# A change to a kernel

A Trainium2 kernel in raw Bass. Each change is traced through the code before it is run; then its result is given, and at the end why.

## The inputs

From the reference program:

~~~python
D_MODEL = 1024
BATCH = 1
SEQ = 512
DEPTH = 2
GRID_W = 64
CTX_LEN = 256
N_MIXERS = 4
N_PER_TYPE = tuple(len(range(m, DEPTH, N_MIXERS)) for m in range(N_MIXERS))
NORM_EPS = 1e-6
CHUNK = 64
HG_DK = 128
HG_HEADS = D_MODEL // HG_DK
HG_DV = D_MODEL // HG_HEADS
HG_WIDTH = HG_HEADS * HG_DK
AT_HD = 64
AT_HEADS = D_MODEL // AT_HD
AT_KV_HEADS = AT_HEADS // 4
AT_GROUP = AT_HEADS // AT_KV_HEADS
AT_Q_DIM = AT_HEADS * AT_HD
AT_KV_DIM = AT_KV_HEADS * AT_HD
AT_QKV_DIM = AT_Q_DIM + 2 * AT_KV_DIM
AT_WINDOW = 128
AT_BLOCK = 128
ROPE_BASE = 10000.0
AXIS_DIM = AT_HD // 2
RT_DK = 256
RT_HEADS = D_MODEL // RT_DK
RT_DV = 2 * RT_DK
RT_QK_DIM = RT_HEADS * RT_DK
RT_V_DIM = RT_HEADS * RT_DV
RT_IN_DIM = 2 * RT_QK_DIM + 2 * RT_V_DIM
RW_HEAD = 64
RW_HEADS = D_MODEL // RW_HEAD
RW_DECAY_LORA = max(32, int(round(1.8 * D_MODEL ** 0.5 / 32)) * 32)
RW_AAA_LORA = max(32, int(round(1.8 * D_MODEL ** 0.5 / 32)) * 32)
RW_GN_EPS = 64e-5
D_FF = 2816
F32 = jnp.float32
~~~

## The kernel

This version passes the check below. Parts that the changes do not touch are left out, as marked.

~~~python
from contextlib import ExitStack
import concourse.bass as bass
from concourse import mybir
F32 = mybir.dt.float32
F32R = mybir.dt.float32r
BF16 = mybir.dt.bfloat16
U8 = mybir.dt.uint8
ALU = mybir.AluOpType
ACT = mybir.ActivationFunctionType
AX = mybir.AxisListType
P = 128
D = 1024
KC = D // P
CTX, LAT = 256, 512
TOK = CTX + LAT
NCH = TOK // P
CCH = CTX // P
# ... lines 18 to 20 left out
HEADS = 8
# ... lines 22 to 24 left out
AT_SCALE = 64 ** -0.5
# ... lines 26 to 28 left out
PC0, PL0, PE0 = 512 - CTX, 512, 512 + LAT
HG0, HG1 = 128, 128 + TOK
HG_HALVES = [(slice(HG0, 512), slice(0, 384)), (slice(512, HG1), slice(384, TOK))]
T_HG, T_HGO = 0, 5 * HEADS
T_FF0 = T_HGO + KC
FF_TILES = 2 * FC + len(GROUPS) * KC
T_AT = T_FF0 + FF_TILES
# ... lines 36 to 40 left out
ADA_ORDER = (0, 2, 1, 3)
# ... lines 42 to 51 left out
class Tally:
    def __init__(self, base=0):
        self.n = base
    def add(self, n=1):
        self.n += n
        return self
    def now(self, back=0):
        return self.n - back
    def some(self, back=0):
        return self.n - back > 0
    def times(self, m, plus):
        return m * self.n + plus
    def half(self, back=0, unit=1):
        return unit * ((self.n - back + 1) // 2)
def trunk(nc, small_in, x_in, ada_in, w_in, ident_in, masks_in, rope_in, rot_in, tri_in, out):
    ctx = ExitStack()
    with ctx:
        def sb(name, shape, dt=F32, scope=ctx):
            return scope.enter_context(nc.sbuf_tensor(name, shape, dt))
# ... lines 71 to 76 stand in the diff
        with ExitStack() as s:
# ... lines 78 to 83 stand in the diff
        ones = sb("ones", [P, 1])
        eps_t = sb("eps_t", [P, 1])
        sqrt_set = sb("sqrt_set", [P, 1])
        masks = sb("masks", [P, LEVELS + 1, P], U8)
        small = sb("small", [P, NSMALL])
        sig_c = sb("sig_c", [P, KC, 2])
        silu_w = sb("silu_w", [P, KC, 32])
# ... lines 91 to 93 left out
        lbt = sb("lbt", [P, 4, HEADS])
        oml = sb("oml", [P, HEADS])
        lbv = sb("lbv", [P, HEADS])
        std6 = sb("std6", [P, NCH])
        rstd6 = sb("rstd6", [P, NCH])
        cw = [sb(f"cw{i}", [P, 10]) for i in range(2)]
        def part(name):
            a, b = SMALL[name]
            return small[:, a:b]
# ... lines 103 to 107 left out
        bqkv = part("bqkv")
# ... lines 109 to 112 left out
        with ExitStack() as s:
# ... lines 114 to 122 left out
            SF = sb("SF", [P, NCH - 1, P], F32, s)
            SB = sb("SB", [P, NCH - 1, P], F32, s)
            KL = [sb(f"KL{i}", [P, TOK], F32, s) for i in range(2)]
        with ExitStack() as s:
            GH = sb("GH", [P, max(GROUPS), TOK], F32R, s)
            GL = sb("GL", [P, max(GROUPS), TOK], F32R, s)
            UW = (GRID_H + 2) * (GRID_W + 2)
            UP = [sb(f"UP{i}", [P, UW + CTX + 2], F32, s) for i in range(2)]
# ... lines 131 to 154 stand in the diff
        MB = ctx.enter_context(nc.psum_tensor("MB", [P, 1024], F32))
        LAT_SLOTS = [t[:, a:a + LAT] for t in (SLOT[0], SLOT[1], MA) for a in (0, 512)]
        NS = len(LAT_SLOTS)
        mask_stage = Y[:, 6:8, :].rearrange("p c t -> p (c t)")[:, 0:(LEVELS + 1) * P]
        SQ = [Y[:, 0, :], Y[:, 1, :]]
        SSQ = Y[:, 2, :]
        NT = [Y[:, 3, :], Y[:, 4, :]]
        small_in_done, rope_done = sem("small_in_done"), sem("rope_done")
        x_in_done = [sem(f"x_in_done{i}") for i in range(4)]
        ident_in_done, masks_in_done = sem("ident_in_done"), sem("masks_in_done")
        ada0_in = [sem(f"ada0_in{i}") for i in range(2 * ADA_FIRST)]
        ada0_used = sem("ada0_used")
        w_in_done = [sem(f"w_in_done{i}") for i in range(NB)]
        piece_in = [sem(f"piece_in{i}") for i in range(4)]
        w_hi_done, w_split = sem("w_hi_done"), sem("w_split")
        tile_done = sem("tile_done")
        evacuated = [sem(f"evacuated{i}") for i in range(2)]
        slot_free = [sem(f"slot_free{i}") for i in range(NS)]
        pair_used = sem("pair_used")
        sig_ready, silu_ready, lb_shifted = sem("sig_ready"), sem("silu_ready"), sem("lb_shifted")
        fold_ready = sem("fold_ready")
        ada_copied, ada_turned, ada_ready = sem("ada_copied"), sem("ada_turned"), sem("ada_ready")
        sq_ready, sq_added = sem("sq_ready"), sem("sq_added")
        ss_ready, std_ready = sem("ss_ready"), sem("std_ready")
        rstd_ready, rstd_spread = sem("rstd_ready"), sem("rstd_spread")
        normed, hi_ready, lo_ready = sem("normed"), sem("hi_ready"), sem("lo_ready")
        dve_step = sem("dve_step")
        gate_sig = sem("gate_sig")
        level_ready, scores_done, scores_read = sem("level_ready"), sem("scores_done"), sem("scores_read")
        keys_ready, keys_mixed = sem("keys_ready"), sem("keys_mixed")
        v_turned, v_ready = sem("v_turned"), sem("v_ready")
        kq_final, k_turned, kt_ready = sem("kq_final"), sem("k_turned"), sem("kt_ready")
        kv_done, states_ready = sem("kv_done"), sem("states_ready")
        early_hi, early_lo = sem("early_hi"), sem("early_lo")
# ... lines 189 to 200 stand in the diff
        def of_level(t, at, tokens, s):
            whole = t[:, :, :]
            return bass.AP(whole.tensor, whole.offset + at, [list(whole.ap[0]), [2 * s, tokens // (2 * s)], [TOK + s, 2], [1, s]])
        def half(t, plane, s, which):
            return t[:, plane, :].rearrange("p (n two s) -> p n two s", two=2, s=s)[:, :, which, :]
        def total(t, plane, s, which):
            return half(t, plane, s, which)[:, :, 0:1]
        def spread_totals(t, plane, s, which):
            return total(t, plane, s, which).to_broadcast([P, TOK // (2 * s), s])
        def padded(u):
            return u[:, 0:UW].rearrange("p (h w) -> p h w", w=GRID_W + 2), u[:, UW:]
# ... lines 212 to 218 stand in the diff
        def pieces_after():
            after, n, t = {}, 4 * ADA_FIRST, 5
            for h in range(HEADS - 1):
                after[t + 1], after[t + 2] = 2, 2
                t += 5
            after[t + 1], after[t + 2] = 2, 2
            t = T_FF0 + 4
            for g, chunks in enumerate(GROUPS):
                for j in range(2 * chunks - 4 * (g == 0)):
                    after[t + j] = 1
                t += 2 * chunks - 4 * (g == 0)
# ... lines 230 to 238 left out
        def _(sp):
            sp.dma_start(small[:, :], small_in).then_inc(small_in_done, 16)
            sp.dma_start(ident[:, :], ident_in).then_inc(ident_in_done, 16)
            for i in range(4):
                sp.dma_start(X[:, 2 * i:2 * i + 2, :], x_in[:, 2 * i:2 * i + 2, :]).then_inc(x_in_done[i], 16)
            for g in range(ADA_FIRST):
                at = 4 * ADA_ORDER[g]
                for k in (0, 2):
                    dst = AR0[:, k:k + 2, :, :] if g == 0 else AD0[:, 4 * g - 4 + k:4 * g - 2 + k, :, :]
                    sp.dma_start(dst, ada_in[at + k:at + k + 2].rearrange("n p (f o) -> p n f o", f=2)).then_inc(ada0_in[2 * g + k // 2], 16)
# ... lines 249 to 253 left out
            def load_piece(n):
# ... lines 255 to 257 left out
                sp.dma_start(AR[i % 4][:, :, :], ada_in[n].rearrange("p (f o) -> p f o", f=2)).then_inc(piece_in[i % 4], 16)
            for t in range(2, TILES):
                if t >= NB:
                    sp.wait_ge(tile_done, t - NB + 1)
# ... lines 262 to 265 left out
                if t == T_AT + 2:
                    for s in range(2):
                        sp.wait_ge(evacuated[s], T_AT // 2)
                    sp.dma_start(rope[:, :, :], rope_in).then_inc(rope_done, 16)
                    sp.dma_start(rotm[:, :], rot_in).then_inc(rope_done, 16)
                    sp.dma_start(tri[:, :, :], tri_in).then_inc(rope_done, 16)
            for c in range(KC):
                sp.wait_ge(out_scaled, c + 1)
                sp.dma_start(out[:, c, :], Y[:, c, CTX:TOK]).then_inc(out_sent, 16)
            sp.wait_ge(out_sent, 16 * KC)
        @block.gpsimd
        def _(pool):
            def split_heads():
                pool.wait_ge(tile_done, T_HGO)
                for h in range(HEADS - 1):
                    pool.wait_ge(y_ready, h + 1)
                    pool.tensor_scalar(HH[:, h, :], Y[:, h, :], 1.0, 0.0, ALU.mult, ALU.add).then_inc(early_hi, 1)
# ... lines 283 to 288 stand in the diff
            turn = nc.tensor.transpose
            tile, rows, pieces, stats, sums, parts = Tally(), Tally(), Tally(), Tally(), Tally(), Tally()
            def chunk(c):
                return slice(PC0 + c * P, PC0 + (c + 1) * P)
            def begin_tile(s):
                assert tile.now() % 2 == s
                tile.add()
                pe.wait_ge(w_split, tile.now())
                if tile.some(2):
                    pe.wait_ge(evacuated[s], tile.half(2))
            def products(s, half, k, hi, lo, kn=KC, hg=False):
                po, to = HG_HALVES[half] if hg else spans(TOK)[half][:2]
                w = tile.now(1) if (tile.now(1)) % 2 == s else tile.now(2)
                mm(SLOT[s][:, po], WH[w % NB][:, k, :], hi[:, k, to], start=(k == 0), stop=False)
                mm(SLOT[s][:, po], WH[w % NB][:, k, :], lo[:, k, to], start=False, stop=False)
                last = mm(SLOT[s][:, po], WL[w % NB][:, k, :], hi[:, k, to], start=False, stop=(k == kn - 1))
                if half == 1 and k == kn - 1:
                    last.then_inc(tile_done, 1)
            def both_halves(s, k, hi, lo, kn=KC):
# ... lines 308 to 311 left out
                if k == kn - 1:
                    last.then_inc(tile_done, 1)
            def half_tile(s, half, hi, lo, kn=KC, hg=False):
                for k in range(kn):
                    products(s, half, k, hi, lo, kn, hg)
            def first_tiles(tokens, tokens1=None, hg=False):
                for s in range(2):
                    begin_tile(s)
                done = parts.now()
                parts.add(KC)
                for k in range(KC):
                    pe.wait_ge(lo_ready, done + k + 1)
                    for s in range(2):
                        for half in range(2) if (tokens, tokens1 or tokens)[s] == TOK else (1,):
                            products(s, half, k, HH, HL, hg=hg)
            def full_tile(s, tokens, hi, lo, kn=KC, hg=False):
                begin_tile(s)
                if tokens == TOK and not hg:
                    for k in range(kn):
                        both_halves(s, k, hi, lo, kn)
                    return
                if tokens == TOK:
                    half_tile(s, 0, hi, lo, kn, hg)
                half_tile(s, 1, hi, lo, kn, hg)
            def third_tile(tokens, hg=False):
                begin_tile(0)
                for k in range(KC):
                    if tokens == TOK and not hg:
                        both_halves(0, k, HH, HL)
                    else:
                        for half in range(2) if tokens == TOK else (1,):
                            products(0, half, k, HH, HL, hg=hg)
# ... lines 344 to 402 left out
            def ada_first(g):
                for k in (0, 2):
                    pe.wait_ge(ada0_in[2 * g + k // 2], 16)
                    src = AR0[:, k:k + 2, :, :] if g == 0 else AD0[:, 4 * g - 4 + k:4 * g - 2 + k, :, :]
# ... lines 407 to 538 left out
            for s in range(2):
                pe.wait_ge(evacuated[s], T_HGO // 2)
# ... lines 541 to 548 left out
            pe.wait_ge(lo_ready, parts.now())
# ... lines 550 to 552 left out
            def feed_forward():
                gated.add(2)
                for g, n in enumerate(GROUPS):
# ... lines 556 to 559 left out
                    ada_tiles(n // 2 - (g == 0), TOK, HH, HL)
                    gated.add(n)
                    begin_tile(0)
                    for k in range(n):
                        if k in (0, n - 1):
                            pe.wait_ge(g_lo, gated.now(k == 0))
                        for half in range(2):
                            products(0, half, k, GH, GL, n)
                    full_tile(1, TOK, GH, GL, n)
                    if g < 2:
                        ada_tiles(1, TOK, GH, GL, n)
                        more_tiles(1, TOK, GH, GL, n)
                    else:
                        more_tiles(KC // 2 - 1, TOK, GH, GL, n)
# ... lines 574 to 655 stand in the diff
            lat = Tally()
            def lat_begin():
                tile.add()
                pe.wait_ge(w_split, tile.now())
                f = lat.now()
                lat.add()
# ... lines 662 to 664 left out
            def lat_products(opened, k, kn, hi, lo):
                f, w = opened
                dst, t = LAT_SLOTS[f % NS], slice(CTX, TOK)
                mm(dst, WH[w % NB][:, k, :], hi[:, k, t], start=(k == 0), stop=False)
                mm(dst, WH[w % NB][:, k, :], lo[:, k, t], start=False, stop=False)
                last = mm(dst, WL[w % NB][:, k, :], hi[:, k, t], start=False, stop=(k == kn - 1))
                if k == kn - 1:
                    last.then_inc(tile_done, 1)
# ... lines 673 to 705 left out
        def _(act):
            go = nc.scalar.activation
# ... lines 708 to 710 left out
            def split_high(last):
                while high.now() <= min(last, TILES - 1):
                    t = high.now()
                    act.wait_ge(w_in_done[t % NB], 16 * (t // NB + 1))
                    go(WH[t % NB][:, :, :], WR[t % NB][:, :, :], ACT.Copy).then_inc(w_hi_done, 1)
                    high.add()
            def next_tile():
                split_high(tile.now() + AHEAD)
                tile.add()
                act.wait_ge(tile_done, tile.now())
            act.wait_ge(small_in_done, 16)
            go(sig_c[:, :, :], c_in, ACT.Sigmoid).then_inc(sig_ready, 1)
            act.wait_ge(lb_shifted, 1)
            go(lbt[:, 0:3, :], lbt[:, 0:3, :], ACT.Exp).then_inc(sig_ready, 1)
# ... lines 725 to 876 left out
            act.wait_ge(y_ready, HEADS)
            mixer_hi(TOK, HEADS - 1)
            tile.add(KC)
            def feed_forward(tokens):
                freed.add(2)
                def body(i, adds):
                    for b in range(2):
# ... lines 884 to 888 left out
                        lat, cx = padded(UP[b])
# ... lines 890 to 893 left out
                        go(ACC[b][:, t0:TOK], SLOT[0][:, PE0 - tokens:PE0], ACT.Identity, scale=cw[b][:, 4:5], bias=cw[b][:, 9:10]).then_inc(evacuated[0], 1)
# ... lines 895 to 899 left out
                        go(ACC[b][:, t0:TOK], ACC[b][:, t0:TOK], ACT.Gelu).then_inc(gelu_done, 1)
                        act.wait_ge(evacuated[1], tile.half())
                        go(GH[:, i * 2 + b:i * 2 + b + 1, t0:TOK].rearrange("p o t -> p (o t)"), ACC[b][:, t0:TOK], ACT.Copy).then_inc(g_hi, 1)
# ... lines 903 to 911 left out
            def lat_feed_forward():
                freed.add(2)
                lat = Tally()
                def spread_out(b):
                    split_high(tile.now() + AHEAD)
                    tile.add()
                    act.wait_ge(tile_done, tile.now())
# ... lines 919 to 924 left out
                    grid, _ = padded(UP[b])
                    go(grid[:, 1:1 + GRID_H, 1:1 + GRID_W], u.rearrange("p (h w) -> p h w", w=GRID_W), ACT.Copy)
                    go(ACC[b][:, CTX:TOK], u, ACT.Identity, scale=cw[b][:, 4:5], bias=cw[b][:, 9:10]).then_inc(slot_free[f % NS], 1)
                    lat.add(2)
                    tile.add()
                def gate_chunk(i, b, back):
                    f = lat.now(1 + 2 * back)
                    act.wait_ge(conv_done, conv_n.now(back))
                    go(ACC[b][:, CTX:TOK], ACC[b][:, CTX:TOK], ACT.Gelu).then_inc(gelu_done, 1)
                    act.wait_ge(slot_free[f % NS], f // NS + 1)
                    go(GH[:, i, CTX:TOK], ACC[b][:, CTX:TOK], ACT.Copy).then_inc(g_hi, 1)
                for g, n in enumerate(GROUPS):
# ... lines 937 to 942 left out
                    lat.add(KC)
                    if g < len(GROUPS) - 1:
                        skip_tiles(KC)
                    else:
                        tile.add(KC)
            conv_n, freed = Tally(), Tally()
# ... lines 949 to 1002 stand in the diff
            lat_feed_forward()
            norm_act(LAT, None, TILES - KC, ring=FF_TILES - KC)
        @block.vector
        def _(dve):
            tt, ts, stt, cp = nc.vector.tensor_tensor, nc.vector.tensor_scalar, nc.vector.scalar_tensor_tensor, nc.vector.tensor_copy
            tile, steps, rows, stats = Tally(), Tally(), Tally(), Tally()
            squares, added, his, spreads = Tally(), Tally(), Tally(), Tally()
            low = Tally()
            def split_low(last):
                while low.now() <= min(last, TILES - 1):
                    t = low.now()
                    dve.wait_ge(w_hi_done, t + 1)
                    tt(WL[t % NB][:, :, :], WR[t % NB][:, :, :], WH[t % NB][:, :, :].bitcast(F32), ALU.subtract).then_inc(w_split, 1)
                    low.add()
            def mark(ins):
                steps.add()
                ins.then_inc(dve_step, 1)
            def settle():
                dve.wait_ge(dve_step, steps.now())
            def link(ins):
                mark(ins)
                settle()
# ... lines 1025 to 1036 left out
            tt(silu_w[:, :, 0:2], c_in, sig_c[:, :, :], ALU.mult).then_inc(silu_ready, 1)
# ... lines 1038 to 1047 left out
            def add_square(c, tokens):
# ... lines 1049 to 1055 left out
                tt(SSQ[:, t], SQ[0][:, t] if c == 1 else SSQ[:, t], SQ[c % 2][:, t], ALU.add).then_inc(sq_added, 1)
            def token_rstd(first):
                stats.add()
                dve.wait_ge(std_ready, stats.now())
                nc.vector.reciprocal(rstd6[:, first:NCH], std6[:, first:NCH]).then_inc(rstd_ready, 1)
# ... lines 1061 to 1063 left out
            tt(fold[:, :], fold[:, :], ident[:, 96:98], ALU.add).then_inc(fold_ready, 1)
# ... lines 1065 to 1246 left out
            def head_step(b, parity, h, j0, tail=True, project=True):
                forget(b, parity, h)
                first = tile.now()
# ... lines 1250 to 1291 left out
            def feed_forward(tokens):
# ... lines 1293 to 1297 left out
                def body(i, adds, col=None):
                    for b in range(2):
# ... lines 1300 to 1304 left out
                        lat, cx = padded(UP[b])
# ... lines 1306 to 1328 left out
                        tt(GL[:, i * 2 + b:i * 2 + b + 1, t0:TOK].rearrange("p o t -> p (o t)"), ACC[b][:, t0:TOK],
                           GH[:, i * 2 + b:i * 2 + b + 1, t0:TOK].rearrange("p o t -> p (o t)").bitcast(F32), ALU.subtract).then_inc(g_lo, 1)
# ... lines 1331 to 1344 left out
            def lat_feed_forward():
                lat = Tally()
                for b in range(2):
                    nc.vector.memset(UP[b][:, :], 0.0).then_inc(g_lo, 1)
                def gate_mult(b, back):
                    f = lat.now(1 + 2 * back)
                    dve.wait_ge(gelu_done, conv_n.now(back))
                    dve.wait_ge(tile_done, tile.now(2 * back))
                    tt(ACC[b][:, CTX:TOK], ACC[b][:, CTX:TOK], LAT_SLOTS[f % NS], ALU.mult).then_inc(slot_free[f % NS], 1)
                def gate_low(i, b, back):
                    dve.wait_ge(g_hi, conv_n.now(back))
                    tt(GL[:, i, CTX:TOK], ACC[b][:, CTX:TOK], GH[:, i, CTX:TOK].bitcast(F32), ALU.subtract).then_inc(g_lo, 1)
                def convolve(n, i, n0):
# ... lines 1358 to 1364 left out
                    grid, _ = padded(UP[b])
# ... lines 1366 to 1368 left out
                    for j, k in enumerate(taps):
                        if i > 0 and j == 2:
                            gate_mult(1 - b, 1)
                        if j == 2:
                            cp(cw[1 - b][:, :], conv[:, n0 + i + 1, :]).then_inc(taps_ready, 1)
# ... lines 1374 to 1383 left out
                def lat_residual(last):
                    for c in range(KC):
# ... lines 1386 to 1389 left out
                        dve.wait_ge(tile_done, tile.now())
                        stt(X[:, c, CTX:TOK], LAT_SLOTS[f % NS], ada[:, 48 + G2 * KC + c, 0:1], X[:, c, CTX:TOK],
                            ALU.mult, ALU.add).then_inc(slot_free[f % NS], 1)
                        if last and c > 0:
                            add_square(c - 1, LAT)
                    if last:
                        add_square(KC - 1, LAT)
                n0 = FC
                for g, n in enumerate(GROUPS):
                    for i in range(n):
                        convolve(n, i, n0)
                    gate_mult((n - 1) % 2, 0)
                    gate_low(n - 1, (n - 1) % 2, 0)
                    n0 += n
# ... lines 1404 to 1464 stand in the diff
            lat_feed_forward()
            norm_dve(LAT, fin_g, None, None)
def kernel(**inputs):
    import ml_dtypes
    import numpy as np
    import concourse.bacc as bacc
# ... lines 1471 to 1491 left out
    def feed(layer):
        up, down = a["ffn_w_up"][layer], a["ffn_w_down"][layer]
        u, v = tiles(up[:, :FF]), tiles(up[:, FF:])
        out, at = [], 0
# ... lines 1496 to 1529 left out
    rope = np.stack([np.tile(np.cos(ang).T, (2, 1)), np.tile(np.sin(ang).T, (2, 1))], axis=1).astype(f)
    rot = np.zeros((P, P), f)
    for m in range(P):
        rot[(m + 16, m) if m % 32 < 16 else (m - 16, m)] = -1.0 if m % 32 < 16 else 1.0
    tri = np.zeros((P, 3, P), np.float32)
# ... lines 1535 to 1537 left out
    tri = tri.astype(ml_dtypes.bfloat16)
# ... lines 1539 to 1550 left out
~~~

## The check

Each version is built for the chip and then run in the instruction-level simulator with its race detector on. The run must end, and the outputs must be finite and agree with the reference within bounds. A version can fail by a data race, a semaphore race, a deadlock, NaN or inf, wrong values, a read of memory that it has not written, or a refusal by the build. The simulator fills memory that was never written with NaN and refuses most reads of bytes that still belong to an earlier tile.

## Change 1, to the kernel above

~~~diff
--- before.py
+++ after.py
@@ -71,6 +71,10 @@
         def sem(name):
             return ctx.enter_context(nc.semaphore(name))
         X = sb("X", [P, KC, TOK])
+        with ExitStack() as s:
+            PT = [[sb(f"PT{i}{b}", [P, 4, 4, P], F32, s) for b in range(2)] for i in range(2)]
+            PT5 = [sb(f"PT5{i}", [P, 4, 2, P], F32, s) for i in range(2)]
+            PB = [sb(f"PB{i}", [P, 5 * P + 1], F32, s) for i in range(3)]
         HH = sb("HH", [P, KC, TOK], F32R)
         HL = sb("HL", [P, KC, TOK], F32R)
         Y = sb("Y", [P, KC, TOK])
@@ -78,6 +82,9 @@
             WR = [sb(f"WR{i}", [P, KC, P], F32, s) for i in range(NB)]
         WL = [sb(f"WL{i}", [P, KC, P], F32R) for i in range(NB)]
         WH = [sb(f"WH{i}", [P, KC, P], F32R) for i in range(NB)]
+        with ExitStack() as s:
+            rope = sb("rope", [P, 2, LAT], F32, s)
+            PB += [sb(f"PB{i}", [P, 5 * P + 1], F32, s) for i in range(3, 7)]
         AR0 = sb("ada_raw", [P, 4, 2, 512])
         AR = [AR0[:, i, :, :] for i in range(4)]
         ident = sb("ident", [P, P])
@@ -131,24 +138,22 @@
             ACC = [sb(f"ACC{i}", [P, TOK], F32, s) for i in range(2)]
             row2 = sb("row2", [P, 512], F32, s)
         with ExitStack() as s:
-            KH = sb("KH", [P, TOK], F32R, s)
-            KO = sb("KO", [P, TOK], F32R, s)
-            QH = sb("QH", [P, 4, LAT], F32R, s)
-            QO = sb("QO", [P, 4, LAT], F32R, s)
+            KH = [sb(f"KH{i}", [P, TOK], F32R, s) for i in range(2)]
+            KO = [sb(f"KO{i}", [P, TOK], F32R, s) for i in range(2)]
+            QH = [sb(f"QH{i}", [P, 4, LAT], F32R, s) for i in range(2)]
+            QO = [sb(f"QO{i}", [P, 4, LAT], F32R, s) for i in range(2)]
             AVT = sb("AVT", [P, TOK], F32, s)
-            AV = sb("AV", [P, NCH, P], F32, s)
+            AV = [sb(f"AV{i}", [P, NCH, P], F32, s) for i in range(2)]
+            KX = sb("KX", [P, CTX], F32, s)
             RAW = [sb(f"RAW{i}", [P, LAT], F32, s) for i in range(2)]
             ROT = sb("ROT", [P, LAT], F32, s)
-            PB = [sb(f"PB{i}", [P, 5 * P], F32, s) for i in range(3)]
-            PT = [sb(f"PT{i}", [P, 5, 4, P], F32, s) for i in range(2)]
             rotm = sb("rotm", [P, P], F32, s)
             tri = sb("tri", [P, 3, P], BF16, s)
+            edge = sb("edge", [P, 9 * P], BF16, s)
+            rot_sign = sb("rot_sign", [P, 1], F32, s)
             nsink = sb("nsink", [P, 16], F32, s)
-            mx = [sb(f"mx{i}", [P, 1], F32, s) for i in range(2)]
-            nm = [sb(f"nm{i}", [P, 1], F32, s) for i in range(2)]
+            nmax = [sb(f"nmax{i}", [P, 1], F32, s) for i in range(4)]
             den = [sb(f"den{i}", [P, 1], F32, s) for i in range(4)]
-            es = [sb(f"es{i}", [P, 1], F32, s) for i in range(4)]
-            den2 = [sb(f"den2{i}", [P, 1], F32, s) for i in range(2)]
             rden = [sb(f"rden{i}", [P, 1], F32, s) for i in range(2)]
         SLOT = [ctx.enter_context(nc.psum_tensor(f"slot{i}", [P, 1024], F32)) for i in range(2)]
         MA = ctx.enter_context(nc.psum_tensor("MA", [P, 1024], F32))
@@ -189,12 +194,12 @@
         o_done, o_squared, o_evac, y_ready = sem("o_done"), sem("o_squared"), sem("o_evac"), sem("y_ready")
         conv_done, gelu_done, g_hi, g_lo = sem("conv_done"), sem("gelu_done"), sem("g_hi"), sem("g_lo")
         taps_ready = sem("taps_ready")
-        rot_done, roped = sem("rot_done"), sem("roped")
+        rope_sum, rope_hi, roped = sem("rope_sum"), sem("rope_hi"), sem("roped")
+        nsink_ready, edge_ready = sem("nsink_ready"), sem("edge_ready")
         at_scores, row_max, probs_ready, probs_scaled = sem("at_scores"), sem("row_max"), sem("probs_ready"), sem("probs_scaled")
-        sink_ready = sem("sink_ready")
-        p_turned, pt_ready, pv_done, at_out = sem("p_turned"), sem("pt_ready"), sem("pv_done"), sem("at_out")
+        sink_col = sem("sink_col")
+        p_turned, pt_ready, last_ready, pv_done, at_out = sem("p_turned"), sem("pt_ready"), sem("last_ready"), sem("pv_done"), sem("at_out")
         out_scaled, out_sent = sem("out_scaled"), sem("out_sent")
-        rope = AR[0]
         BACK, FORE = 0, 1
         def ada_row(n):
             return row0 if n < ADA_FIRST else RB if n < ADA_FIRST + HEADS else row2
@@ -212,7 +217,15 @@
         def window(bi):
             first = max(bi - 1, 0)
             return first, min(bi + 1, LAT // P - 1) - first + 1
-        UNITS = [(bi, half, r) for bi in range(LAT // P) for half in range(2) for r in range(4)]
+        UNITS = [(i, bi, r, half) for i in range(2) for bi in range(LAT // P) for r in range(4) for half in range(2)]
+        PAIRS = len(UNITS) // 2
+        BLOCKS = PAIRS // 4
+        LEAD = 2
+        NPB = len(PB)
+        def chunks(u):
+            return 2 + window(UNITS[u][1])[1]
+        def fifths(u):
+            return sum(1 for j in range(0, u, 4) if chunks(j) == 5)
         def spans(layer_tokens):
             lat = (slice(PL0, PE0), slice(CTX, TOK), 0)
             return [(slice(PC0, PL0), slice(0, CTX), 1), lat] if layer_tokens == TOK else [lat]
@@ -283,6 +296,16 @@
                     pool.wait_ge(early_hi, h + 1)
                     pool.tensor_tensor(HL[:, h, :], Y[:, h, :], HH[:, h, :].bitcast(F32), ALU.subtract).then_inc(early_lo, 1)
             split_heads()
+            def sink_columns():
+                pool.wait_ge(nsink_ready, 1)
+                for u in range(len(UNITS)):
+                    i, bi, r, part = UNITS[u]
+                    hd, n = i * 8 + part * 4 + r, chunks(u)
+                    if u >= NPB:
+                        pool.wait_ge(p_turned, u - NPB + 1)
+                    pool.tensor_scalar(PB[u % NPB][:, n * P:n * P + 1], nsink[:, hd:hd + 1], 1.0, 0.0, ALU.mult, ALU.add).then_inc(sink_col, 1)
+            pool.wait_ge(tile_done, T_AT + 12)
+            sink_columns()
         @block.tensor
         def _(pe):
             mm = nc.tensor.matmul
@@ -574,82 +597,87 @@
             norm_pe(0)
             feed_forward()
             norm_pe(0)
-            rot, unit, block_n, vals = Tally(2), Tally(), Tally(), Tally(HEADS)
-            def rotate(b, s, back=0):
-                pe.wait_ge(evacuated[s], tile.half(back))
-                rot.add()
-                pe.wait_ge(roped, rot.now(1))
-                mm(MA[:, 0:LAT], rotm[:, :], RAW[b][:, :], start=True, stop=True).then_inc(rot_done, 1)
-            def at_score(u, bi, half, r):
-                hp = slice(64 * half, 64 * half + 64)
-                S = (MB, MA)[u % 2]
+            vals = Tally(HEADS)
+            def value_turns(dst):
+                for c in range(NCH):
+                    last = turn(dst[:, chunk(c)], AVT[:, c * P:(c + 1) * P], ident[:, :])
+                last.then_inc(v_turned, 1)
+            def at_projections():
+                first_tiles(TOK, LAT)
+                third_tile(LAT)
+                full_tile(1, LAT, HH, HL)
+                full_tile(0, LAT, HH, HL)
+                full_tile(1, TOK, HH, HL)
+                full_tile(0, TOK, HH, HL)
+                value_turns(MB)
+                for j in range(4):
+                    full_tile((j + 1) % 2, LAT, HH, HL)
+                full_tile(1, TOK, HH, HL)
+            def at_scores_of(k):
+                i, bi, r, _ = UNITS[2 * k]
+                pe.wait_ge(roped, 5 * i + 2 + r)
+                if k >= 1:
+                    pe.wait_ge(row_max, 2 * k)
                 first, n = window(bi)
+                q = slice(bi * P, (bi + 1) * P)
+                lat = slice(CTX + first * P, CTX + (first + n) * P)
+                for po, to in ((slice(PC0, PL0), slice(0, CTX)), (slice(PL0, PL0 + n * P), lat)):
+                    for e, (a, b) in enumerate(((QH, KH), (QH, KO), (QO, KH))):
+                        for part, S in enumerate((MB, MA)):
+                            hp = slice(64 * part, 64 * part + 64)
+                            last = mm(S[:, po], a[i][hp, r, q], b[i][hp, to], start=(e == 0), stop=(e == 2))
+                last.then_inc(at_scores, 2)
+            def at_turn(u):
+                _, bi, r, part = UNITS[u]
+                pe.wait_ge(probs_scaled, u + 1)
                 if u >= 2:
-                    pe.wait_ge(probs_ready, unit.times(1, (u - 1)))
-                q = slice(bi * P, (bi + 1) * P)
-                parts_of = [(QH, KH), (QH, KO), (QO, KH)]
-                for e, (a, b) in enumerate(parts_of):
-                    mm(S[:, PC0:PL0], a[hp, r, q], b[hp, 0:CTX], start=(e == 0), stop=(e == 2))
-                edges = ([(0, 0)] if bi > 0 else []) + ([(n - 1, 1)] if bi < LAT // P - 1 else [])
-                for e, (a, b) in enumerate(parts_of):
-                    mm(S[:, PL0:PL0 + n * P], a[hp, r, q], b[hp, CTX + first * P:CTX + (first + n) * P], start=(e == 0), stop=False)
-                for e, (at, which) in enumerate(edges):
-                    last = mm(S[:, PL0 + at * P:PL0 + (at + 1) * P], tri[:, 2, :], tri[:, which, :], start=False, stop=(e == len(edges) - 1))
-                last.then_inc(at_scores, 1)
-            def at_turn(u, bi, half, r):
-                pe.wait_ge(probs_scaled, unit.times(1, (u + 1)))
-                if u >= 1:
-                    pe.wait_ge(pt_ready, unit.times(1, u))
-                for c in range(2 + window(bi)[1]):
-                    last = turn(SLOT[0][:, chunk(c)], PB[u % 3][:, c * P:(c + 1) * P], ident[:, :])
+                    pe.wait_ge(pt_ready, u - 1)
+                for c in range(4):
+                    last = turn(SLOT[0][:, 512 * part + c * P:512 * part + (c + 1) * P], PB[u % NPB][:, c * P:(c + 1) * P], ident[:, :])
+                if chunks(u) == 5:
+                    if u % 4 == 0 and fifths(u):
+                        pe.wait_ge(last_ready, fifths(u))
+                    at = (2 * (r % 2) + part) * P
+                    last = turn(SLOT[1][:, at:at + P], PB[u % NPB][:, 4 * P:5 * P], ident[:, :])
                 last.then_inc(p_turned, 1)
-            def at_values(v, bi, half):
+            def at_values(v, cs):
+                i, bi, _, _ = UNITS[8 * v]
                 first, n = window(bi)
-                pe.wait_ge(pt_ready, unit.times(1, (4 * v + 4)))
-                if half == 0 and bi > 0:
-                    pe.wait_ge(at_out, block_n.times(1, bi))
-                for j, c in enumerate([0, 1] + [CCH + first + j for j in range(n)]):
-                    last = mm(SLOT[1][64 * half:64 * half + 64, 0:512], AV[:, c, 64 * half:64 * half + 64],
-                              PT[v % 2][:, j, :, :].rearrange("p r q -> p (r q)"), start=(j == 0), stop=(j == n + 1))
-                last.then_inc(pv_done, 1)
-            def two_key_heads(i):
-                first_tiles(TOK, LAT)
-                parts.add(-KC)
-                pe.wait_ge(rope_done, 48)
-                rotate(0, 0, 1)
-                for r in range(1, 4):
-                    if r == 1:
-                        third_tile(LAT)
-                    else:
-                        full_tile((r + 1) % 2, LAT, HH, HL)
-                    rotate(r % 2, r % 2, 1)
-                begin_tile(1)
-                half_tile(1, 0, HH, HL)
-                rotate(0, 0, 1)
-                half_tile(1, 1, HH, HL)
-                at_score(0, *UNITS[0])
-                pe.wait_ge(roped, rot.now())
-                at_score(1, *UNITS[1])
+                at = [0, 1] + [CCH + first + j for j in range(n)]
+                if cs[0] == 0:
+                    pe.wait_ge(pt_ready, 8 * v + 8)
+                    if n == 3:
+                        pe.wait_ge(last_ready, fifths(8 * v + 8))
+                    if v > 0:
+                        pe.wait_ge(at_out, v)
+                for c in cs:
+                    for part in range(2):
+                        hp = slice(64 * part, 64 * part + 64)
+                        probs = PT[v % 2][part][:, c, :, :] if c < 4 else PT5[v % 2][:, :, part, :]
+                        last = mm(SLOT[1][hp, 512:1024], AV[i][:, at[c], hp], probs, start=(c == 0), stop=(c == n + 1))
+                if cs[-1] == n + 1:
+                    last.then_inc(pv_done, 1)
+            def attention():
+                at_scores_of(0)
+                pe.wait_ge(evacuated[0], tile.half(1))
                 pe.wait_ge(evacuated[1], tile.half())
-                for c in range(NCH):
-                    last = turn(SLOT[0][:, chunk(c)], AVT[:, c * P:(c + 1) * P], ident[:, :])
-                last.then_inc(v_turned, 1)
-                at_score(2, *UNITS[2])
-                vals.add()
-                pe.wait_ge(v_ready, vals.now())
-                for u in range(len(UNITS)):
-                    if u + 3 < len(UNITS):
-                        at_score(u + 3, *UNITS[u + 3])
-                    if u % 4 == 0 and u:
-                        at_values(u // 4 - 1, *UNITS[u - 1][:2])
-                    at_turn(u, *UNITS[u])
-                at_values(7, *UNITS[-1][:2])
-                unit.add(len(UNITS))
-                block_n.add(LAT // P)
-                pe.wait_ge(at_out, block_n.now())
-            for i in range(2):
-                two_key_heads(i)
-            parts.add(KC)
+                value_turns(SLOT[0])
+                at_scores_of(1)
+                pe.wait_ge(v_ready, vals.now(-2))
+                for k in range(PAIRS):
+                    if k + LEAD < PAIRS:
+                        at_scores_of(k + LEAD)
+                    at_turn(2 * k)
+                    at_turn(2 * k + 1)
+                    if k >= 4:
+                        v, n = k // 4 - 1, chunks(8 * (k // 4 - 1))
+                        cs = ((0, 1), (2, 3), (4,), ())[k % 4][:max(0, n - 2 * (k % 4))]
+                        if cs:
+                            at_values(v, cs)
+                at_values(BLOCKS - 1, range(chunks(8 * (BLOCKS - 1))))
+                pe.wait_ge(at_out, BLOCKS)
+            at_projections()
+            attention()
             first_tiles(LAT)
             more_tiles(KC // 2 - 1, LAT, HH, HL)
             norm_pe(CCH)
@@ -949,54 +977,65 @@
             norm_act(TOK, SH2 * KC, T_HGO)
             feed_forward(TOK)
             norm_act(TOK, 48 + SH1 * KC, T_AT - KC)
-            rot, unit, pair = Tally(), Tally(), Tally()
-            def at_exp(u, i, half, r):
-                hd = slice(i * 8 + half * 4 + r, i * 8 + half * 4 + r + 1)
-                S = (MB, MA)[u % 2]
-                n = 2 + window(UNITS[u][0])[1]
-                act.wait_ge(row_max, unit.times(1, (u + 1)))
-                if u >= 3:
-                    act.wait_ge(p_turned, unit.times(1, (u - 2)))
-                go(PB[u % 3][:, 0:n * P], S[:, PC0:PC0 + n * P], ACT.Exp, scale=AT_SCALE, bias=nm[u % 2][:, :], accum_out=den[u % 4][:, :]).then_inc(probs_ready, 1)
-                go(es[u % 4][:, :], nsink[:, hd], ACT.Exp, scale=-1.0, bias=nm[u % 2][:, :]).then_inc(sink_ready, 1)
-            def at_copy(u):
-                bi, half, r = UNITS[u]
-                n = 2 + window(bi)[1]
-                v = u // 4
-                act.wait_ge(p_turned, unit.times(1, (u + 1)))
-                if v >= 2 and r == 0:
-                    act.wait_ge(pv_done, pair.times(1, (v - 1)))
-                go(PT[v % 2][:, 0:n, r, :], SLOT[0][:, PC0:PC0 + n * P].rearrange("p (n q) -> p n q", q=P), ACT.Copy).then_inc(pt_ready, 1)
-            def two_key_heads(i):
-                def raw(b, s, j):
-                    act.wait_ge(roped, rot.now(1))
-                    rot.add()
-                    go(RAW[b][:, :], SLOT[s][:, PL0:PE0], ACT.Identity, bias=bqkv[:, i * 6 + j:i * 6 + j + 1]).then_inc(evacuated[s], 1)
-                next_tile()
-                go(AVT[:, 0:CTX], SLOT[0][:, PC0:PL0], ACT.Identity, bias=bqkv[:, i * 6:i * 6 + 1])
-                raw(0, 0, 0)
-                for r in range(4):
+            vals = Tally(HEADS)
+            def raw(s, j):
+                if j % 6 > 0:
                     next_tile()
-                    raw((r + 1) % 2, (r + 1) % 2, 1 + r)
-                next_tile()
-                go(AVT[:, :], SLOT[1][:, PC0:PE0], ACT.Identity, bias=bqkv[:, i * 6 + 5:i * 6 + 5 + 1]).then_inc(evacuated[1], 1)
-                at_exp(0, i, *UNITS[0][1:])
-                at_exp(1, i, *UNITS[1][1:])
+                n = j - j // 6
+                if n >= 2:
+                    act.wait_ge(roped, n - 1)
+                go(RAW[n % 2][:, :], SLOT[s][:, PL0:PE0], ACT.Identity, bias=bqkv[:, j:j + 1]).then_inc(evacuated[s], 1)
+            def rounded(i, j):
+                act.wait_ge(rope_sum, 5 * i + j + 1)
+                dst = KH[i][:, CTX:TOK] if j == 0 else QH[i][:, j - 1, :]
+                go(dst, RAW[(5 * i + j) % 2][:, :], ACT.Copy).then_inc(rope_hi, 1)
+            def value_copy_at(i, src):
                 vals.add()
                 act.wait_ge(v_turned, vals.now())
-                go(AV[:, :, :], SLOT[0][:, PC0:PE0].rearrange("p (c f) -> p c f", f=P), ACT.Copy).then_inc(v_ready, 1)
-                at_exp(2, i, *UNITS[2][1:])
-                for u in range(len(UNITS)):
-                    at_copy(u)
-                    if u + 3 < len(UNITS):
-                        at_exp(u + 3, i, *UNITS[u + 3][1:])
-                unit.add(len(UNITS))
-                pair.add(8)
-            vals = Tally(HEADS)
-            rot.add(2)
+                go(AV[i][:, :, :], src[:, PC0:PE0].rearrange("p (c f) -> p c f", f=P), ACT.Copy).then_inc(v_ready, 1)
+            def projected(i):
+                next_tile()
+                if i == 1:
+                    act.wait_ge(roped, 1)
+                go(KX[:, :], SLOT[0][:, PC0:PL0], ACT.Identity, bias=bqkv[:, i * 6:i * 6 + 1])
+                raw(0, i * 6)
+                if i == 1:
+                    value_copy_at(0, MB)
+                for j in range(1, 5):
+                    raw(j % 2, i * 6 + j)
+                    rounded(i, j - 1)
+                next_tile()
+                go(AVT[:, :], SLOT[1][:, PC0:PE0], ACT.Identity, bias=bqkv[:, i * 6 + 5:i * 6 + 6]).then_inc(evacuated[1], 1)
+                rounded(i, 4)
+            def at_exp(u):
+                n = chunks(u) * P + 1
+                act.wait_ge(row_max, u + 1)
+                act.wait_ge(sink_col, u + 1)
+                go(PB[u % NPB][:, 0:n], PB[u % NPB][:, 0:n], ACT.Exp, scale=-1.0, bias=nmax[u % 4][:, :], accum_out=den[u % 4][:, :]).then_inc(probs_ready, 1)
+            def at_copy(u):
+                _, _, r, part = UNITS[u]
+                v = u // 8
+                act.wait_ge(p_turned, u + 1)
+                if v >= 2 and u % 8 == 0:
+                    act.wait_ge(pv_done, v - 1)
+                go(PT[v % 2][part][:, :, r, :], SLOT[0][:, 512 * part:512 * part + 512].rearrange("p (c q) -> p c q", q=P), ACT.Copy).then_inc(pt_ready, 1)
+                if chunks(u) == 5 and u % 4 == 3:
+                    go(PT5[v % 2][:, r - 1:r + 1, :, :], SLOT[1][:, 0:512].rearrange("p (r h q) -> p r h q", r=2, h=2), ACT.Copy).then_inc(last_ready, 1)
+            def attention():
+                at_exp(0)
+                at_exp(1)
+                value_copy_at(1, SLOT[0])
+                for u in range(2, 2 * LEAD):
+                    at_exp(u)
+                for k in range(PAIRS):
+                    at_copy(2 * k)
+                    at_copy(2 * k + 1)
+                    for u in range(2 * k + 2 * LEAD, min(2 * k + 2 * LEAD + 2, len(UNITS))):
+                        at_exp(u)
             for i in range(2):
-                two_key_heads(i)
-            act.wait_ge(at_out, 8)
+                projected(i)
+            attention()
+            act.wait_ge(at_out, BLOCKS)
             mixer_hi(LAT)
             tile.add(KC)
             norm_act(LAT, 48 + SH2 * KC, T_ATO)
@@ -1404,61 +1443,82 @@
                     lat_residual(g == len(GROUPS) - 1)
             feed_forward(TOK)
             norm_dve(TOK, norm_g[0][:, 1, :], 48 + SC1 * KC, 48 + SH1 * KC)
-            ts(nsink[:, :], part("sink"), -1.0, None, ALU.mult).then_inc(roped, 2)
-            dve.wait_ge(roped, 2)
+            ts(nsink[:, :], part("sink"), -1.0, None, ALU.mult).then_inc(nsink_ready, 1)
+            mark(nc.vector.memset(edge[:, :], 0.0))
             dve.wait_ge(rope_done, 48)
-            rot, unit, pair, block_n = Tally(), Tally(), Tally(), Tally()
-            def rope_one(hi, lo, b):
-                rot.add()
-                dve.wait_ge(rot_done, rot.now())
+            settle()
+            mark(nc.vector.tensor_reduce(rot_sign[:, :], rotm[:, :], AX.X, ALU.add))
+            mark(cp(edge[:, 2 * P:3 * P], tri[:, 0, :]))
+            mark(cp(edge[:, 4 * P:5 * P], tri[:, 1, :]))
+            mark(cp(edge[:, 8 * P:9 * P], tri[:, 1, :]))
+            settle()
+            link(ts(rope[:, 1, :], rope[:, 1, :], rot_sign[:, :], -1.0, ALU.mult, ALU.mult))
+            SWAP = [(p + 16) % 32 for p in range(32)]
+            def rope_sums(n):
+                b = n % 2
+                i, j = n // 5, n % 5
+                dve.wait_ge(evacuated[j % 2], (T_AT + 6 * i + j) // 2 + 1)
+                link(nc.vector.stream_shuffle(ROT[:, :], RAW[b][:, :], SWAP))
                 mark(tt(RAW[b][:, :], RAW[b][:, :], rope[:, 0, :], ALU.mult))
-                mark(tt(ROT[:, :], MA[:, 0:LAT], rope[:, 1, :], ALU.mult))
+                mark(tt(ROT[:, :], ROT[:, :], rope[:, 1, :], ALU.mult))
                 settle()
-                link(tt(RAW[b][:, :], RAW[b][:, :], ROT[:, :], ALU.add))
-                link(cp(hi, RAW[b][:, :]))
-                tt(lo, RAW[b][:, :], hi.bitcast(F32), ALU.subtract).then_inc(roped, 1)
-            def softmax(u, i):
-                if u < len(UNITS):
-                    bi, half, r = UNITS[u]
-                    hd = slice(i * 8 + half * 4 + r, i * 8 + half * 4 + r + 1)
-                    n = 2 + window(bi)[1]
-                    dve.wait_ge(at_scores, unit.times(1, (u + 1)))
-                    mark(nc.vector.tensor_reduce(mx[u % 2][:, :], (MB, MA)[u % 2][:, PC0:PC0 + n * P], AX.X, ALU.max))
-                w = u - 2
-                if w >= 0:
-                    dve.wait_ge(sink_ready, unit.times(1, (w + 1)))
-                    mark(tt(den[w % 4][:, :], den[w % 4][:, :], es[w % 4][:, :], ALU.add))
-                if u < len(UNITS):
-                    dve.wait_ge(dve_step, steps.now(int(w >= 0)))
-                    ts(nm[u % 2][:, :], mx[u % 2][:, :], -AT_SCALE, nsink[:, hd], ALU.mult, ALU.min).then_inc(row_max, 1)
-                if w >= 0:
-                    settle()
-                    link(nc.vector.reciprocal(rden[w % 2][:, :], den[w % 4][:, :]))
-                    n = 2 + window(UNITS[w][0])[1]
-                    ts(PB[w % 3][:, 0:n * P], PB[w % 3][:, 0:n * P], rden[w % 2][:, :], None, ALU.mult).then_inc(probs_scaled, 1)
-            def at_evac(bi, i):
-                dve.wait_ge(pv_done, pair.now() + 2 * (bi + 1))
-                cp(Y[:, i * 4:i * 4 + 4, CTX + bi * P:CTX + (bi + 1) * P], SLOT[1][:, 0:512].rearrange("p (r q) -> p r q", q=P)).then_inc(at_out, 1)
-            def two_key_heads(i):
+                tt(RAW[b][:, :], RAW[b][:, :], ROT[:, :], ALU.add).then_inc(rope_sum, 1)
+            def rope_low(n):
+                i, j = n // 5, n % 5
+                hi, lo = (KH[i][:, CTX:TOK], KO[i][:, CTX:TOK]) if j == 0 else (QH[i][:, j - 1, :], QO[i][:, j - 1, :])
+                dve.wait_ge(rope_hi, n + 1)
+                tt(lo, RAW[n % 2][:, :], hi.bitcast(F32), ALU.subtract).then_inc(roped, 1)
+            def projected(i):
                 first = tile.now()
-                rope_one(KH[:, CTX:TOK], KO[:, CTX:TOK], 0)
-                link(cp(KH[:, 0:CTX], AVT[:, 0:CTX]))
-                mark(tt(KO[:, 0:CTX], AVT[:, 0:CTX], KH[:, 0:CTX].bitcast(F32), ALU.subtract))
+                rope_sums(5 * i)
+                link(cp(KH[i][:, 0:CTX], KX[:, :]))
+                mark(tt(KO[i][:, 0:CTX], KX[:, :], KH[i][:, 0:CTX].bitcast(F32), ALU.subtract))
+                settle()
                 split_low(first + 3)
-                for r in range(4):
-                    rope_one(QH[:, r, :], QO[:, r, :], (r + 1) % 2)
-                    split_low(first + min(r + 4, 7))
-                for u in range(len(UNITS) + 2):
-                    softmax(u, i)
-                    w = u - 4
-                    if w % 8 == 0 and w > 0:
-                        at_evac(w // 8 - 1, i)
-                at_evac(3, i)
-                unit.add(32)
-                pair.add(8)
+                rope_low(5 * i)
+                for j in range(1, 5):
+                    rope_sums(5 * i + j)
+                    split_low(first + j + 3)
+                    rope_low(5 * i + j)
                 tile.add(6)
+            def edges(bi):
+                at = 5 if bi == 0 else 0
+                return edge[:, at * P:(at + 2 + window(bi)[1]) * P]
+            def masked_max(u):
+                i, bi, r, part = UNITS[u]
+                hd, n = i * 8 + part * 4 + r, chunks(u)
+                dve.wait_ge(at_scores, u + 1 + (u + 1) % 2)
+                if u >= NPB:
+                    dve.wait_ge(p_turned, u - NPB + 1)
+                if u >= 4:
+                    dve.wait_ge(probs_ready, u - 3)
+                nc.vector.tensor_tensor_reduce(PB[u % NPB][:, 0:n * P], (MB, MA)[part][:, PC0:PC0 + n * P], edges(bi), -AT_SCALE,
+                                               nsink[:, hd:hd + 1], ALU.add, ALU.min, nmax[u % 4][:, :]).then_inc(row_max, 1)
+            def scaled_probs(u):
+                n = chunks(u) * P
+                dve.wait_ge(probs_ready, u + 1)
+                link(nc.vector.reciprocal(rden[u % 2][:, :], den[u % 4][:, :]))
+                ts(PB[u % NPB][:, 0:n], PB[u % NPB][:, 0:n], rden[u % 2][:, :], None, ALU.mult).then_inc(probs_scaled, 1)
+            def at_evac(v):
+                i, bi, _, _ = UNITS[8 * v]
+                dve.wait_ge(pv_done, v + 1)
+                cp(Y[:, i * 4:i * 4 + 4, CTX + bi * P:CTX + (bi + 1) * P], SLOT[1][:, 512:1024].rearrange("p (r q) -> p r q", q=P)).then_inc(at_out, 1)
+            def attention():
+                for u in range(2 * LEAD):
+                    masked_max(u)
+                    if u >= 2:
+                        scaled_probs(u - 2)
+                for k in range(PAIRS):
+                    for u in range(2 * k + 2, min(2 * k + 4, len(UNITS))):
+                        scaled_probs(u)
+                    for u in range(2 * k + 2 * LEAD, min(2 * k + 2 * LEAD + 2, len(UNITS))):
+                        masked_max(u)
+                    if k % 4 == 3 and k > 4:
+                        at_evac(k // 4 - 1)
+                at_evac(BLOCKS - 1)
             for i in range(2):
-                two_key_heads(i)
+                projected(i)
+            attention()
             mixer_lo(LAT)
             last_residual(LAT, 48 + G1 * KC)
             norm_dve(LAT, norm_g[1][:, 1, :], 48 + SC2 * KC, 48 + SH2 * KC)
~~~

### Trace

1. The hunks in order.
 - PT, PT5 and PB0–2 move into a closed scope after `X`, so HH/HL are laid over them.
 - `rope` and PB3–6 go into a closed scope before AR0.
 - KH/KO/QH/QO/AV are doubled; KX, edge, rot_sign and nmax are new; mx, nm, es and den2 go.
 - Semaphores rope_sum, rope_hi, nsink_ready, edge_ready, sink_col and last_ready are new; rot_done and sink_ready go.
 - UNITS becomes 64 entries (i, bi, r, half), with PAIRS 32, BLOCKS 8, LEAD 2, NPB 7.
 - Pool writes a sink column into each PB.
 - PE runs all 12 projection tiles, then attention by pairs, with value turns into MB (i=0) and SLOT[0] (i=1).
 - ACT rounds the roped tensors, exponentiates PB in place and copies PT and PT5.
 - DVE ropes by `stream_shuffle`, adds `edge` in `tensor_tensor_reduce`, scales and evacuates.

2. Overlay of HH/HL. PT is 4 × 8192 = 32768 B, PT5 is 2 × 4096 = 8192 and PB0–2 are 3 × 2564 = 7692, together 48652. HH plus HL is 2 × 24576 = 49152, so 500 B remain for padding. Can PB or PT be written while a projection still reads HH? Pool waits `pe... tile_done, T_AT + 12`, in code `pool.wait_ge(tile_done, T_AT + 12)`. DVE's first PB write waits `at_scores`, which PE raises after all projections, and the Trainium skill (TensorE page) says matmuls complete in program order. ACT writes PT only after `p_turned`. At the far end, `act.wait_ge(at_out, BLOCKS)` holds `mixer_hi`.

3. Overlay of AR0: 4096 + 4 × 2564 = 14352 against 16384. `rope` keeps AR[0]'s bytes; PB3–6 are written only after T_AT+12, long after layer 0's pieces. The KH scope adds up to about 65.4 KB; FF's is about 64.7 KB if the largest group is 8. Growth is small and NB is not printed, so no total is formed.

4. Rope without the matmul. Row p of rotm sums to +1 for p%32<16 and -1 otherwise; times -1.0 gives -1 for the low half. The old product gave -x[m+16] there, and SWAP brings x[p+16]. The signs agree. `link` after the shuffle makes ROT ready, and `settle` precedes the add.

5. Mask and softmax. `edge` holds 0,0,t0,0,t1,0,0,0,t1. bi=0 takes blocks 5–8 (0,0,0,t1); bi=1 takes 0–4; bi=3 takes 0–3 (0,0,t0,0). PB becomes -AT_SCALE·(S+mask), nmax the minimum with nsink, and exp(-PB+nmax) is the wanted weight; the sink column gives exp(sink-m) inside `accum_out`. Whether tri[:,2] is an identity is decided by left-out host lines.

6. PB ring. Unit 7 reuses PB0: pool and DVE both wait `p_turned` ≥ 1. The sink column at n·P is outside DVE's 0:n·P, and ACT waits both `row_max` and `sink_col`. For u=63 both wait 57, the turn of unit 56, which sits in the same slot. Ordered.

7. Pair semaphores. `at_scores` rises by 2; u=0 and u=1 both wait 2, u=63 waits 64. `at_scores_of(k)` waits row_max 2k, so pair k-1 has been read. SLOT[0] bank `part` is rewritten after pt_ready u-1, that is, after unit u-2's copy. at_evac runs at k=7,…,31 for v=0…6 and then v=7: eight increments, matching BLOCKS.

8. Value turns. The old code had `pe.wait_ge(evacuated[1], tile.half())` right before the turns of AVT. The new `value_turns` has no wait, and `attention()` restores both evacuated waits only for its own call with SLOT[0]. In `at_projections` the lines are `full_tile(1, TOK, HH, HL)`, `full_tile(0, TOK, HH, HL)`, `value_turns(MB)`. Is AVT's write ordered before these reads?

9. Numbers for that question. Projection tiles are 0 (K, slot 0), 1–4 (queries, slots 1,0,1,0), 5 (V, slot 1), 6 (second K, slot 0). ACT writes AVT from tile 5 with `.then_inc(evacuated[1], 1)`, the third slot-1 evacuation of this phase. PE's begin_tile for tile 6 has n = T_AT+7 and waits `evacuated[0]` ≥ half(2) = T_AT/2 + 3. That is query tile 4's evacuation, which ACT issues before the AVT write. begin_tile for tile 5 waited evacuated[1] ≥ T_AT/2 + 2, tile 3. The wait that would cover AVT comes with tile 7, after the turns.

10. Could `w_split` for tile 6 carry the order? DVE's `split_low(first + 6)` falls in trip j=3, before `rope_sums(4)`. ACT's `rounded(0, 3)`, needing rope_sum 4, comes before the AVT write, and `rounded(0, 4)` after it. The split needs ACT's high half of tile 6 from `split_high`. If that high half came in tile 6's own `next_tile`, ACT would first stand at `rounded(0, 4)`, which needs rope_sum 5 from a DVE still waiting for that half: a cycle. So a live run splits it in tile 5's `next_tile` at the latest, ahead of the AVT write. No order comes from there. `tile_done` runs from PE to ACT, the wrong direction. `both_halves` has its matmul lines left out; nothing printed puts a wait on evacuated[1] there.

11. Consequence: after tile 5's `tile_done`, ACT writes AVT while PE runs tile 6 and then transposes AVT, with no semaphore between. Tile 6's matmuls make a late write unlikely in time, but time is not an order; the Trainium skill's architecture page says the engines run in parallel and synchronize only through semaphores. The accesses are an unordered SBUF write and read of AVT.

12. Remaining places. MB is copied by `value_copy_at(0, MB)` before later raw evacuations on ACT; the last projection tile waits for one of those before `at_scores_of(0)` rewrites MB. AVT's second write follows `act.wait_ge(v_turned, ...)`. RAW reuse waits `roped` n-1, and KX's second write waits `roped` 1. PT5 is guarded by `last_ready` and `pv_done`. No further fault appears.

13. Weighing: the unguarded AVT read is in straight-line code on every schedule, and precedes attention. A happens-before detector should report it even where the values come out right. The forecast is a data race on AVT; the doubt left is a left-out line or a detector that goes by observed times.

Verdict before the run: it fails with a data race (chance of passing: 9 in 100).

### Result

The version failed with a data race.

~~~text
RaceCondition: Single-core race (core 0)
READ(AVT) without proper synchronization with prior op WRITE(AVT) which is Activation instruction #565, but this READ is only synchronized with Activation instructions through #562.
Prior Instruction I-12633 : ACT Activation wait:S[tile_done]>=122 out=[dt.float32@AVT_set:[[768, 128], [1, 768]]] in=[dt.float32@slot1_set+256:[[1024, 128], [1, 768]], dt.float32@small_set+624:[[655, 128], [1, 1]], 1, 0] func=ActivationFunctionType.Identity  update:S[evacuated1]++1
Current Instruction I-8401 :  PE Matmult out=[dt.float32@MB_set+256:[[1024, 128], [1, 128]]] in=[dt.float32@ident_set:[[128, 128], [1, 128]], dt.float32@AVT_set:[[768, 128], [1, 128]]] start_tensor_calc=True stop_tensor_calc=True is_transpose=True tile_size=(128, 128) tile_position=(0, 0) 
~~~

## Trying a fix

Steps 8 to 11 found this fault. The unordered write is ACT instruction #565, released by `tile_done` ≥ 122, thus V tile 5 with T_AT = 116; PE's order stops at #562. The transposes into MB need `evacuated[1]` ≥ 61, which is `tile.half(1)` after tile 6.

~~~diff
--- before.py
+++ after.py
@@ -610,4 +610,5 @@
                 full_tile(1, TOK, HH, HL)
                 full_tile(0, TOK, HH, HL)
+                pe.wait_ge(evacuated[1], tile.half(1))
                 value_turns(MB)
                 for j in range(4):
~~~

With 123 tiles begun, `tile.half(1)` is 61, the increment carried by the AVT write. PE then reads AVT only after it. No cycle appears: before that write ACT needs tile 5 and `rounded(0, 3)`, and neither depends on the turns. The second call in `attention()` already has both waits with right counts. The remaining risk is a fault later in attention that this race hid, or one resting on left-out lines, such as the mask or the bounds. Chance of passing: 77 in 100.

The patched version passed the check.

The run confirms that the wait closes the AVT race and that no other fault shows in the simulator; the patched version was not run on a chip. The patch cures the fault with no more order than needed. It gives up only an overlap of the turns with the AVT copy: `begin_tile` of the next projection tile waits for the same count, 61.

## Why change 1 failed

An engine may read what another engine wrote only after a wait that orders the read after the write: a wait that counts the write's own increment, or one that is itself reached only after the write, directly or through a chain of waits. The rule comes from the message and the Trainium skill's architecture page: engines synchronize only through semaphores. The earlier kernel had `pe.wait_ge(evacuated[1], tile.half())` directly before these turns. A chip could read stale AVT; the projection tile in between makes that improbable in time but orders nothing (not run).

The trace in hindsight. The forecast was right, by the right cause. Steps 8 to 11 decided it; step 9's counts come to evacuated[0] 61 and evacuated[1] 60, and both hold. Step 3's 65.4 KB rests on unprinted padding: the bare sum is 65132 B. Steps 5 and 10 leaned on left-out lines: tri's host code and `both_halves`. The message settles the second: nothing there orders the read with the write. The pass of the patched version, which differs by one wait, bears out in the simulator the overlays, the rope signs, the mask and the PB ring that steps 2 to 6 closed.

To carry over. When a change moves a read of an evacuated buffer to another place in the schedule, check that some wait before the new place, direct or through a chain, still covers that very evacuation, and count whether the nearest remaining wait is on the other slot's semaphore.
